# A change to a kernel

A Trainium2 kernel in raw Bass. Each change is traced through the code before it is run; then its result is given, and at the end why.

## The inputs

From the reference program:

~~~python
D_MODEL = 1024
BATCH = 1
SEQ = 512
DEPTH = 2
GRID_W = 64
Q_BLOCK = 128
RET_CHUNK = 128
NORM_EPS = 1e-6
DIFF_HEADS = 4
DIFF_HEAD_DIM = 64
DIFF_V_DIM = 2 * DIFF_HEAD_DIM
DIFF_WIDTH = DIFF_HEADS * DIFF_V_DIM
PARTIAL_ROT_DIM = DIFF_HEAD_DIM // 4
PARTIAL_ROPE_THETA = 500000.0
RET_HEADS = 4
RET_KEY_DIM = 128
RET_VAL_DIM = 128
RET_WIDTH = RET_HEADS * RET_VAL_DIM
RET_ROPE_THETA = 10000.0
GQA_Q_HEADS = 8
GQA_KV_HEADS = 2
GQA_GROUP = GQA_Q_HEADS // GQA_KV_HEADS
GQA_HEAD_DIM = 64
GQA_WIDTH = GQA_Q_HEADS * GQA_HEAD_DIM
AXIAL_DIM = GQA_HEAD_DIM // 2
AXIAL_ROPE_THETA = 10000.0
N_BRANCHES = 3
BRANCH_WIDTH = 512
D_FF = 4 * D_MODEL
IN_COLS = 7424
CTX_LEN = 256
D_MIX = D_MODEL
F_GROUPS = 4
F_GROUP_DIM = 64
F_WIDTH = F_GROUPS * F_GROUP_DIM
MLA_HEADS = 8
QK_NOPE_DIM = 64
QK_ROPE_DIM = 32
V_HEAD_DIM = 64
MLA_WIDTH = MLA_HEADS * V_HEAD_DIM
Q_LORA_RANK = 256
KV_LORA_RANK = 128
CONV_WIDTH = D_MIX - F_WIDTH - MLA_WIDTH
CONV_KERNEL = 31
N_MOD = 6
EPS = 1e-6
def setup_inputs(seed=0):
    out = dict(first_inputs(seed))
    for name, value in second_inputs(seed + 1).items():
        if name != "x":
            out[name + "_2"] = value
    return out
def setup_inputs(seed=0):
    import zlib
    import numpy as np
    out = dict(_drawn_inputs(seed))
    spreads = {}
    factors = {'diff_q_norm': 5.298,
     'diff_k_norm': 5.998,
     'diff_subln': 5.267,
     'ret_group_norm': 7.385,
     'gqa_q_norm': 8.0,
     'gqa_k_norm': 8.0,
     'ctx_2': 8.0,
     'c_ctx_2': 3.646,
     'b_mod_2': 5.203,
     'norm1_g_2': 8.0,
     'q_norm_g_2': 8.0,
     'w_uq_2': 3.764,
     'kv_norm_g_2': 8.0,
     'b_dw_2': 33.455,
     'conv_ln_g_2': 8.0,
     'conv_ln_b_2': 39.998,
     'norm2_g_2': 3.433}
    for name, (base, spread) in spreads.items():
        noise = np.random.default_rng([zlib.crc32(name.encode()), seed]).standard_normal(out[name].shape)
        drawn = base * np.exp(spread * noise) if base else spread * noise
        out[name] = __import__('jax').numpy.asarray(drawn.astype(out[name].dtype))
    for name, factor in factors.items():
        out[name] = (out[name] * factor).astype(out[name].dtype)
    return out
~~~

## The kernel

This version passes the check below. Parts that the changes do not touch are left out, as marked.

~~~python
import math
from contextlib import ExitStack
import numpy as np
import concourse.bass as bass
from concourse import mybir
F32 = mybir.dt.float32
F32R = mybir.dt.float32r
ACT = mybir.ActivationFunctionType
ALU = mybir.AluOpType
AX = mybir.AxisListType
P = 128
SEQ = 512
CTX = 256
ALL = SEQ + CTX
D = 1024
KT = D // P
DEPTH = 2
GRID_W = 64
NORM_EPS = 1e-6
HEAD_EPS = 1e-5
DIFF_HEADS, RET_HEADS, GQA_KV = 4, 4, 2
DIFF_Q, DIFF_K, DIFF_V = 0, 512, 1024
RET_Q, RET_K, RET_V, RET_G = 1536, 2048, 2560, 3072
GQA_Q, GQA_K, GQA_V = 3584, 4096, 4224
GATES = 4352
BRANCHES = 3
QUARTERS = 4
RAW = 4
PARTS = 4
TOEPLITZ = SEQ + SEQ - P
ROW = {}
# ... lines 32 to 39 left out
PARAM_ROWS = _at
MOD_COLS = 6 * KT
class Seq:
    def __init__(self):
        self.n = 0
    def __call__(self, count=1):
        self.n += count
        return self.n - count
class Step:
    def __init__(self, name, width=0, aux=None, branch=None, chunk=None, column=None, columns=None, d=None, dst=None,
                 gain=None, gate_reuse=None, h=None, hd=None, head=None, index=None, jt=None, kind=None, last=None,
                 layer=None, maps=None, n=None, norm=None, pair=None, part=None, qt=None, root=None, rope=None,
                 scale=None, score=None, slot=None, sq=None, t=None, table=None, tap=None, tile=None, tiles=None,
                 use=None, v=None, what=None):
        self.name, self.width = name, width
        self.aux, self.branch, self.chunk, self.column, self.columns, self.d = aux, branch, chunk, column, columns, d
        self.dst, self.gain, self.gate_reuse, self.h, self.hd, self.head = dst, gain, gate_reuse, h, hd, head
        self.index, self.jt, self.kind, self.last, self.layer, self.maps = index, jt, kind, last, layer, maps
        self.n, self.norm, self.pair, self.part, self.qt, self.root = n, norm, pair, part, qt, root
        self.rope, self.scale, self.score, self.slot, self.sq, self.t = rope, scale, score, slot, sq, t
        self.table, self.tap, self.tile, self.tiles, self.use, self.v = table, tap, tile, tiles, use, v
        self.what = what
def interleave(a, b):
    out, i, j = [], 0, 0
    while i < len(a) or j < len(b):
        if j >= len(b) or (i < len(a) and i * len(b) <= j * len(a)):
            out.append(a[i])
            i += 1
        else:
            out.append(b[j])
            j += 1
    return out
def flat(steps):
    return [s for item in steps for s in (item if isinstance(item, list) else [item])]
def head_schedule(layer, num):
    heads = [("gqa", 0), ("ret", 0), ("gqa", 1), ("diff", 0), ("diff", 1), ("ret", 1), ("diff", 2), ("ret", 2),
             ("diff", 3), ("ret", 3)]
    projected, attended, finished = [], [], []
    for kind, h in heads:
        hd = num["head"]()
        made, att, fin = [], [], []
        def project(use, columns, **more):
            made.append(Step("project", use=use, columns=columns, kind=kind, hd=hd, layer=layer, **more))
        def rope(dst, slot, table, gain=None):
            r = Step("rope", dst=dst, slot=slot, table=table, gain=gain, hd=hd)
            return r
        if kind == "diff":
            q = rope("q", 0, 0, ROW["diff_q_norm"] + layer)
            k = rope("k", 0, 0, ROW["diff_k_norm"] + layer)
            project("normed", DIFF_Q + P * h, rope=q)
            project("normed", DIFF_K + P * h, rope=k)
            made.append(Step("head_norm", rope=q))
            project("value", DIFF_V + P * h)
            made += [Step("rotate", rope=q), Step("head_norm", rope=k), Step("rotate", rope=k),
                     Step("value_turn", hd=hd)]
            units = [Step("score", maps=2, qt=t, hd=hd, kind=kind, h=h, layer=layer) for t in range(4)]
        elif kind == "ret":
            q, k = rope("q", 0, 1), rope("k", 0, 1)
            project("plain", RET_Q + P * h, rope=q, scale=1.0)
            project("plain", RET_K + P * h, rope=k, scale=P ** -0.5)
            made.append(Step("rotate", rope=q))
            project("value", RET_V + P * h)
            made.append(Step("rotate", rope=k))
            project("swish", RET_G + P * h)
            made.append(Step("value_turn", hd=hd))
            units = []
        else:
            q0, q1 = (rope("q", s, 2, ROW["gqa_q_norm"] + layer) for s in range(2))
            k = rope("k", 0, 2, ROW["gqa_k_norm"] + layer)
            project("normed", GQA_Q + 2 * P * h, rope=q0)
            project("normed", GQA_K + 64 * h, rope=k)
            made.append(Step("head_norm", rope=q0))
            project("value", GQA_V + 64 * h)
            made += [Step("rotate", rope=q0), Step("head_norm", rope=k)]
            project("normed", GQA_Q + 2 * P * h + P, rope=q1)
            made += [Step("rotate", rope=k), Step("value_turn", hd=hd), Step("head_norm", rope=q1),
                     Step("rotate", rope=q1)]
            units = [Step("score", maps=1, qt=t, hd=hd, kind=kind, h=h, part=j, layer=layer)
                     for j in range(4) for t in range(4)]
        if kind == "ret":
            att.append(Step("decay", h=h, layer=layer, hd=hd))
            att += [Step("ret_score", jt=t, hd=hd) for t in range(4)]
            att.append(Step("attend", hd=hd, kind=kind, h=h, layer=layer))
            fin = [Step("ret_mean", head=att[-1])]
        else:
            ahead = 1 if kind == "diff" else 2
            for unit in units[:ahead]:
                att.append([unit, Step("softmax", score=unit)])
            for n, unit in enumerate(units):
                done = [Step("weights", score=unit)]
                if n + ahead < len(units):
                    att.append(units[n + ahead])
                    done.append(Step("softmax", score=units[n + ahead]))
                att.append(done)
                if unit.qt == 3:
                    att.append(Step("attend", hd=hd, kind=kind, h=h, layer=layer,
                                    part=unit.part if kind == "gqa" else 0))
        if kind != "gqa":
            fin.append(Step("final", head=att[-1]))
        projected.append(made)
        attended.append(att)
        finished.append(fin)
    order = []
    n = len(heads)
    for i in range(n + 2):
        a = (finished[i - 2] if i >= 2 else []) + (attended[i - 1] if 1 <= i <= n else [])
        made = projected[i] if i < n else []
        if 1 <= i <= n:
            columns = range(MOD_COLS * (i - 1) // n, MOD_COLS * i // n)
            made = interleave(made, [Step("mod", layer=layer, column=c) for c in columns])
        parts = [[Step("part", index=i, head=s) for i in range(PARTS - 1)] if s.name == "project" else [] for s in made]
        order += flat(interleave(a, [step for s, before in zip(made, parts) for step in before + [s]]))
    return order
def number_steps(order, num, last):
    for s in order:
        if s.name == "part" and s.index == 0:
            s.head.chunk, s.head.tile = num["chunk"](), num["tile"]()
        elif s.name == "project":
            if s.use in ("normed", "plain"):
                s.rope.n, s.rope.tile, s.rope.normed = num["rope"](), s.tile, s.use == "normed"
            if s.use == "normed":
                s.rope.sq = num["sq"]()
            if s.use == "value":
                s.earlier_turn, last["value_tile"] = last["value_turn"], s.tile
            if s.use == "swish":
                s.swish, s.earlier_tile = num["swish"](), last["swish_tile"]
                last["swish_tile"] = s.tile
        elif s.name == "mod":
            s.chunk, s.tile = num["chunk"](), num["tile"]()
        elif s.name == "head_norm":
            s.rope.sum_aux, s.rope.root, s.rope.norm = num["aux"](), num["root"](), num["normed"]()
        elif s.name == "rotate":
            s.rope.rot_aux, s.rope.rot = num["aux"](), num["rot"]()
            s.rope.free_after = last.get(("attend", s.rope.hd - 2), -1)
            last["ropes", s.rope.hd] = s.rope.rot + 1
        elif s.name == "value_turn":
            s.turn, s.tile = num["turn"](), last["value_tile"]
            last["value_turn"] = s.turn
            s.free_after = last.get(("attend", s.hd - 2), -1)
        elif s.name == "decay":
            s.n, s.turns, s.atts = num["decay"](), num["turn"].n, num["attend"].n
        elif s.name == "score":
            if num["unit"].n % 2 and s.maps == 2:
                num["unit"]()
            s.unit, s.max = num["unit"](s.maps), num["max"](s.maps)
            s.ropes_done = last["ropes", s.hd]
        elif s.name == "softmax":
            sc = s.score
            s.earlier_turn = max([last.get(("turned", (sc.unit + m) % 4), -1) for m in range(sc.maps)])
        elif s.name == "ret_score":
            s.unit, s.att, s.decay = num["unit"](), num["attend"].n, num["decay"].n - 1
            s.ropes_done = last["ropes", s.hd]
            if s.jt == 0:
                s.decay = last["decay", s.hd]
        elif s.name == "weights":
            s.w, s.turn, s.att = num["w"](), num["turn"](), num["attend"].n
            for m in range(s.score.maps):
                last["turned", (s.score.unit + m) % 4] = s.turn
        elif s.name == "attend":
            s.att = num["attend"]()
            s.last_turn, s.last_unit = num["turn"].n - 1, num["unit"].n - 1
            last["attend", s.hd] = s.att
            if s.kind != "gqa":
                s.earlier_split = last["final"]
            if s.kind == "diff":
                s.final_sq = num["final_sq"]()
            elif s.kind == "gqa":
                s.gqa = num["gqa"]()
        elif s.name == "ret_mean":
            s.aux, s.mean = num["aux"](), num["mean"]()
            s.head.final_sq = num["final_sq"]()
        elif s.name == "final":
            s.aux, s.root, s.v = num["aux"](), num["root"](), num["split"]()
            last["final"] = s.v
        if s.name == "decay":
            last["decay", s.hd] = s.n
    return order
def gate_schedule(num):
    order, used = [], {}
    for pair in range(KT // 2):
        for n in range(BRANCHES):
            branch = Step("branch", n=n, pair=pair, chunk=num["chunk"](), aux=num["aux"](2))
            order.append(branch)
            for t in range(2):
                s = Step("gate", n=n, pair=pair, t=t, d=2 * pair + t, chunk=num["chunk"](), tile=num["tile"](),
                         branch=branch, gate_reuse=used.get(t))
                used[t] = branch.aux + t
                if n == BRANCHES - 1:
                    s.v = num["split"]()
                order.append(s)
    return order
MLA_HEADS = 8
PROBS = 3
QK = 96
IN_FOURIER, IN_Q, IN_KV, IN_KR, IN_CONV, IN_GATE = 0, 256, 512, 576, 672, 928
TAPS = 31
PAD = TAPS // 2
CONV_IN = 2 * PAD + SEQ + 2 * PAD + CTX
CONV_OUT = SEQ + 2 * PAD + CTX
def mixer_schedule(last):
    width = SEQ if last else ALL
    begin = []
    for use, column, slot in (("conv", IN_CONV, 0), ("conv_gate", IN_GATE, 0), ("conv", IN_CONV + P, 1),
                              ("conv_gate", IN_GATE + P, 1), ("fourier", IN_FOURIER, 0),
                              ("fourier", IN_FOURIER + P, 1), ("kv", IN_KV, 0), ("kr", IN_KR, 0), ("q", IN_Q, 0),
                              ("q", IN_Q + P, 1)):
        begin.append(Step("in", use=use, column=column, slot=slot, width=ALL if use in ("kv", "kr") else width))
    main = [Step("key_rotate"), Step("rank_norm", what="kv", tiles=1, width=ALL)]
    main += [Step("fourier_features", index=i) for i in range(2 if last else 3)]
    main.append(Step("rank_norm", what="q", tiles=2, width=width))
    main += [Step("fourier_positions", index=t, width=width) for t in range(2)] \
        + [Step("fourier_map", index=t, width=width) for t in range(2)]
    main += [Step("values", index=i) for i in range(3)]
    def head(h):
        return [Step("head_query", h=h, width=width), Step("head_key", h=h), Step("head_rotate", h=h, width=width)]
    main += head(0)
    late = []
    per_head = 4 if last else 6
    units = [Step("mla_score", h=h, qt=t) for h in range(MLA_HEADS) for t in range(per_head)]
    for unit in units[:2]:
        main.append([unit, Step("mla_softmax", score=unit)])
    attend = None
    for h in range(MLA_HEADS):
        early, rest = [], []
        for t in range(per_head):
            n = per_head * h + t
            steps = early if t < per_head - 2 else rest
            done = [Step("mla_weights", score=units[n])]
            ahead = []
            if n + 2 < len(units):
                ahead.append(units[n + 2])
                done.append(Step("mla_softmax", score=units[n + 2]))
            if attend:
                ahead.append(attend)
                attend = None
            steps += [ahead, done]
        attend = Step("mla_attend", h=h, width=width)
        steps = interleave(early, head(h + 1) if h + 1 < MLA_HEADS else []) + rest
        (main if h < MLA_HEADS - 2 else late).extend(steps)
    late.append(attend)
    taps = [Step("tap", tap=t) for t in range(TAPS)]
    finish = [Step("conv_mean", width=width), Step("conv_norm", width=width)] \
        + [Step("conv_map", t=t, width=width) for t in range(2)]
    return flat(begin + interleave(main, taps) + interleave(late, finish))
def number_mixer(order, num, mark):
    for s in order:
        if s.name == "in":
            s.chunk, s.tile = num["chunk"](), num["tile"]()
            if s.use == "conv_gate":
                s.conv = num["conv_in"]()
            mark[s.use, s.slot] = s.tile
        elif s.name in ("key_rotate", "head_query", "head_key", "head_rotate", "values", "fourier_features",
                        "fourier_positions", "fourier_map", "mla_score", "conv_map"):
            s.tile, s.ring = num["tile"](), num["ring"]()
            if s.name in ("fourier_map", "conv_map"):
                s.y = num["y"]()
            if s.name == "key_rotate":
                s.source = mark["kr", 0]
                s.key_rope = num["key_rope"]()
            if s.name == "head_query":
                s.ropes = num["mla_rope"].n
                mark["query"] = s.tile
            if s.name == "head_key":
                s.free_after = mark.get(("mla_attend", s.h - 2), -1)
                mark["key", s.h] = s.tile
            if s.name == "head_rotate":
                s.source, s.rope = mark["query"], num["mla_rope"]()
                s.free_after = mark.get(("mla_attend", s.h - 2), -1)
                mark["mla_rope", s.h] = s.rope
            if s.name == "mla_score":
                s.max = num["mla_unit"]()
                s.rope, s.key_tile = mark["mla_rope", s.h], mark["key", s.h]
            if s.name.startswith("fourier") or s.name == "values":
                mark[s.name, s.index] = s.tile
        elif s.name == "mla_softmax":
            s.earlier_turn = mark.get(("mla_turned", s.score.max % PROBS), -1)
        elif s.name == "rank_norm":
            s.sq, s.mid, s.root = num["sq"](s.tiles), num["mid"](), num["root"]()
            s.source = [mark[s.what, t] for t in range(s.tiles)]
            s.normed = num["rank_normed"](s.tiles)
            mark["normed", s.what] = s.normed + s.tiles
        elif s.name == "tap":
            s.conv = num["conv_in"].n
        elif s.name == "mla_weights":
            s.w, s.mid, s.att, s.made = num["mla_w"](), num["mid"](), num["mla_att"].n, num["mid_made"]()
            mark["mla_turned", s.score.max % PROBS] = s.mid
        elif s.name == "mla_attend":
            s.att, s.mid, s.y = num["mla_att"](), num["mid"].n, num["y"]()
            mark["mla_attend", s.h] = s.att
        elif s.name == "conv_mean":
            s.mid, s.conv, s.made = num["mid"](), num["conv_done"](), num["mid_made"]()
        elif s.name == "conv_norm":
            s.mid, s.root, s.conv, s.made = num["mid"](), num["root"](), num["conv_normed"](), num["mid_made"]()
    return order
class Plan:
    def __init__(self):
        num = self.num = {k: Seq() for k in (
            "max head chunk tile rope sq value swish aux root normed rot turn decay unit pair w attend final_sq "
            "conv_in mid_made conv_done conv_normed ring y key_rope mla_rope mla_unit mla_w mla_att mid rank_normed "
            "gqa mean split final gate norm norm_tile mlp_tile residual x_turn").split()}
        last = {"value_turn": -1, "swish_tile": -1, "final": -1}
        self.layers = []
        for layer in range(DEPTH):
            s = Step("layer", layer=layer)
            s.norm1 = self.norm(KT)
            s.heads = number_steps(head_schedule(layer, num), num, last)
            s.heads_split_end = num["split"].n
            s.gates = gate_schedule(num)
            s.gates_split_end, s.attends, s.gates_aux_end = num["split"].n, num["attend"].n, num["aux"].n
            s.out = self.linear(KT)
            s.norm2 = self.norm(KT)
            s.mlp = self.linear(2 * KT * QUARTERS)
            s.mlp.tile_m = num["mlp_tile"](KT * QUARTERS)
            self.layers.append(s)
        self.context_tile = num["tile"](2)
        self.param_mid = num["mid"]()
        num["mid_made"]()
        self.first_chunks, self.first_tiles = num["chunk"].n, self.context_tile
        mark, self.second = {}, []
        for layer in range(DEPTH):
            last_one = layer == DEPTH - 1
            s = Step("layer", layer=layer, last=last_one, width=SEQ if last_one else ALL)
            s.norm1 = self.norm(KT, "mid", ALL)
            s.mixer = number_mixer(mixer_schedule(last_one), num, mark)
            s.marks = dict(mark)
            s.mixed_tiles, s.mixed_atts = num["tile"].n, num["mla_att"].n
            s.out = self.linear(KT)
            s.norm2 = self.norm(KT, "mid", s.width)
            s.mlp = self.linear(2 * KT * QUARTERS)
            s.mlp.tile_m = num["mlp_tile"](KT * QUARTERS)
            self.second.append(s)
        self.final = self.norm(KT, "mid", SEQ)
        for parts, after in ((self.layers, None), (self.second, self.final)):
            for s, t in zip(parts, parts[1:] + [None]):
                s.next_norm = t.norm1 if t else after
        self.final_tile, self.final_ring = num["tile"](KT), num["ring"](KT)
        self.chunks = num["chunk"].n
        assert self.chunks % RAW == 0
    def norm(self, tiles, bank="aux", width=SEQ):
        n = self.num
        return Step("norm", tiles=tiles, width=width, sq=n["sq"](tiles), aux=n[bank](), root=n["root"](), v=n["split"](tiles),
                    chunk=n["chunk"].n, tile=n["tile"].n, norm=n["norm"]())
    def linear(self, tiles):
        n = self.num
        return Step("linear", tiles=tiles, chunk=n["chunk"](tiles), tile=n["tile"](tiles))
def constants():
    f = np.float32
    pos = np.arange(SEQ, dtype=f)
    def angles(p, dim, theta):
        inv = (f(theta) ** (-np.arange(0, dim, 2, dtype=f) / f(dim))).astype(f)
        return (p[:, None] * inv[None, :]).astype(f).astype(np.float64)
    def table(blocks):
        cos, sin = np.ones((P, SEQ)), np.zeros((P, SEQ))
        rot = np.zeros((P, P))
        for at, ang in blocks:
            n = ang.shape[1]
            for half in range(2):
                cos[at + half * n:at + (half + 1) * n] = np.cos(ang).T
                sin[at + half * n:at + (half + 1) * n] = np.sin(ang).T
            for j in range(n):
                rot[at + n + j, at + j] = -1.0
                rot[at + j, at + n + j] = 1.0
        return cos, sin, rot
    partial = angles(pos, 16, 500000.0)
    ret = angles(pos, P, 10000.0)
    row = angles(np.floor(pos / GRID_W), 32, 10000.0)
    col = angles(pos % GRID_W, 32, 10000.0)
    tables = [table([(0, partial), (64, partial)]), table([(0, ret)]),
              table([(0, row), (32, col), (64, row), (96, col)])]
    ropes = np.stack([t[i] for t in tables for i in range(2)]).astype(f)
    halves = np.kron(np.eye(2), np.ones((64, 64)))
    mats = np.stack([t[2] for t in tables] + [halves, np.ones((P, P))]).astype(f)
    x = np.arange(TOEPLITZ)[None, :] - (SEQ - P) - np.arange(P)[:, None]
    mask = np.kron(np.eye(2), np.ones((64, 1)))
    inv = (f(10000.0) ** (-np.arange(0, 16, 2, dtype=f) / f(16))).astype(f)
    ang = np.concatenate([np.floor(pos / GRID_W)[:, None] * inv, (pos % GRID_W)[:, None] * inv], axis=-1)
    ang = ang.astype(f).astype(np.float64)
    mcos, msin, mrot = np.ones((P, SEQ)), np.zeros((P, SEQ)), np.zeros((P, P))
    for half in range(2):
        mcos[64 + 16 * half:80 + 16 * half, :SEQ] = np.cos(ang).T
        msin[64 + 16 * half:80 + 16 * half, :SEQ] = np.sin(ang).T
    for j in range(16):
        mrot[80 + j, 64 + j] = -1.0
        mrot[64 + j, 80 + j] = 1.0
    w = 2 * np.pi * np.outer(np.arange(64), np.arange(64)) / 64
    features = np.concatenate([np.kron(np.eye(2), np.cos(w)), np.kron(np.eye(2), np.sin(w))], axis=1)
    w = 2 * np.pi * (np.outer(np.arange(SEQ), np.arange(SEQ)) % SEQ) / SEQ
    second = {"mla_ropes": np.stack([mcos, msin]).astype(f), "mats2": np.stack([np.ones((P, P)), mrot]).astype(f),
              "dft_features": features.astype(f), "dft_positions": np.stack([np.cos(w), -np.sin(w)]).astype(f)}
    return {**second, "ropes": ropes, "mats": mats, "lag": x.astype(f), "halves_mask": mask.astype(f)}
def build(nc, a, out):
    plan = Plan()
    ctx = ExitStack()
    with ctx:
        def sb(name, shape, dt=F32, scope=ctx):
            return scope.enter_context(nc.sbuf_tensor(name, shape, dt))
        def sem(name):
            return ctx.enter_context(nc.semaphore(name))
        wraw = sb("wraw", [P, RAW, 1024])
        whi = sb("whi", [P, 2, 1024], F32R)
        wlo = sb("wlo", [P, 2, 1024], F32R)
        ident = sb("ident", [P, P])
        ones_row = sb("ones_row", [1, P])
        one = sb("one", [P, 1])
        par = sb("par", [P, P])
        decays = sb("decays", [P, DEPTH * 2 * RET_HEADS])
        neg_lam = sb("neg_lam", [P, DEPTH])
        par_mod = sb("par_mod", [P, 2 * MOD_COLS])
        par_dw = sb("par_dw", [P, DEPTH * TAPS * 2])
        mod = sb("mod", [P, DEPTH, MOD_COLS, 2])
        silu = sb("silu", [P, KT, 2])
        silu_parts = sb("silu_parts", [P, KT, 4], F32R)
        one_scope = ExitStack()
        h = sb("h", [P, KT, SEQ], scope=one_scope)
        mats = sb("mats", [P, 5, P], scope=one_scope)
        uhi = sb("uhi", [P, KT, SEQ], F32R, one_scope)
        ulo = sb("ulo", [P, KT, SEQ], F32R, one_scope)
        bhi = sb("bhi", [P, 12, SEQ], F32R, one_scope)
        blo = sb("blo", [P, 12, SEQ], F32R, one_scope)
        mhi, mlo = bhi[:, 0:KT], blo[:, 0:KT]
        sq = sb("sq", [P, 2, SEQ], scope=one_scope)
        root = sb("root", [P, 2, SEQ], scope=one_scope)
        rawb = sb("rawb", [P, 2, SEQ], scope=one_scope)
        vst = rawb
        ropes = sb("ropes", [P, 6, SEQ], scope=one_scope)
        lag = sb("lag", [P, TOEPLITZ], scope=one_scope)
        halves_mask = sb("halves_mask", [P, 2], scope=one_scope)
        small = sb("small", [P, 16 + 8 + 4], scope=one_scope)
        negmax = sb("negmax", [P, 4], scope=one_scope)
        sums = sb("sums", [P, 4], scope=one_scope)
        inv = sb("inv", [P, 4], scope=one_scope)
        first_scope = ExitStack()
        prow = sb("prow", [P, P], scope=first_scope)
        drow = sb("drow", [1, DEPTH * 2 * RET_HEADS], scope=first_scope)
# ... lines 474 to 540 left out
        mla_ropes = sb("mla_ropes", [P, 2, SEQ])
        wuq = sb("wuq", [P, 2, MLA_HEADS * QK])
        wukv = sb("wukv", [P, 8, P])
        wfour = sb("wfour", [P, 2, 2 * P])
# ... lines 545 to 548 left out
        ps = ctx.enter_context(nc.psum_tensor("ps", [P, 8, 512], F32))
        AUX, SCORE, TURN, ATT = 2, 4, 6, 7
# ... lines 551 to 586 left out
        def bank_wait(eng, sems, n):
            if n >= 2:
                eng.wait_ge(sems[n % 2], n // 2)
        def bank_done(eng, sems, n):
            eng.wait_ge(sems[n % 2], n // 2 + 1)
        def buffer_wait(eng, s, n, depth=2):
            if n >= depth:
                eng.wait_ge(s, n - depth + 1)
        def ring(n):
            return ps[:, 2 * (n % 2):2 * (n % 2) + 2, :].rearrange("p b c -> p (b c)")
        mid = ps[:, 4:6, :].rearrange("p b c -> p (b c)")
        def pieces(width, first=0):
            return [(lo, min(lo + 512, width)) for lo in range(first, width, 512)]
        @block.sync
        def _(sp):
            sp.dma_start(xrow[:, :, :], a["x"][0].rearrange("(t p) d -> p t d", p=P)).then_inc(x_in, 16)
            def rows(name, view, at=0, width=P):
                n = view.shape[0]
                sp.dma_start(prow[ROW[name]:ROW[name] + n, at:at + width], view).then_inc(param_in, 16)
                return 1
            n = 0
            for name in ("attn_norm", "mlp_norm", "ret_group_norm", "norm1_g_2", "norm2_g_2", "q_norm_g_2",
# ... lines 609 to 625 left out
            def slot(chunk):
                if chunk >= RAW:
                    sp.wait_ge(w_split, chunk - RAW + 1)
                return chunk % RAW
            def column_chunk(chunk, w, column):
                r = slot(chunk)
                sp.dma_start(wraw[:, r, :].rearrange("p (k c) -> p k c", c=P),
                             w[:, column:column + P].rearrange("(k p) c -> p k c", p=P)).then_inc(raw_in[r], 16)
# ... lines 634 to 650 left out
            for s in plan.layers:
                l = s.layer
                for step in s.heads:
                    if step.name == "mod":
                        column_chunk(step.chunk, a["w_mod_2"][step.layer], P * step.column)
                    if step.name != "project":
                        continue
                    if step.kind == "gqa" and step.columns >= GQA_K:
                        r = slot(step.chunk)
                        src = a["w_in"][l][:, step.columns:step.columns + 64].rearrange("(k p) c -> p k c", p=P)
# ... lines 661 to 713 left out
        def _(pool):
# ... lines 715 to 722 left out
            def split(i, r):
                pool.wait_ge(raw_in[r], 16 * i + 16)
                if not isinstance(i, int) or RAW * i + r >= 2:
                    pool.wait_ge(chunk_done, RAW * i + r - 1)
                pool.tensor_tensor(whi[:, r % 2], wraw[:, r], ones, ALU.mult).then_inc(w_hi, 1)
                pool.wait_ge(w_hi, RAW * i + r + 1)
                pool.tensor_tensor(wlo[:, r % 2], wraw[:, r], whi[:, r % 2].bitcast(F32), ALU.subtract)\
                    .then_inc(w_split, 1)
            def splits(first, end):
                while first < end and first % RAW:
                    split(first // RAW, first % RAW)
                    first += 1
                with pool.Fori(first // RAW, end // RAW) as i:
                    for r in range(RAW):
                        split(i, r)
                for chunk in range(RAW * (end // RAW), end):
                    split(chunk // RAW, chunk % RAW)
            def taps(l):
                total, product = cacc[:, 1, :], tapped[:, 0:CONV_OUT]
                def weight(tap):
                    at = 2 * TAPS * l + 1 + 2 * tap
                    g = par_dw[:, at:at + 1] if isinstance(tap, int) else par_dw[:, bass.ds(at, 1)]
                    return g.broadcast_to([P, CONV_OUT])
                pool.wait_ge(conv_in, 2 * (l + 1))
                done = TAPS * l
                pool.tensor_tensor(product, cu[:, 1, 0:CONV_OUT], weight(0), ALU.mult).then_inc(tap_made, 1)
                pool.wait_ge(tap_made, done + 1)
                b = ROW["b_dw_2"] + 2 * l + 1
                pool.tensor_tensor(total, product, par[:, b:b + 1].broadcast_to([P, CONV_OUT]), ALU.add)\
                    .then_inc(tap_added, 1)
                with pool.Fori(1, TAPS) as tap:
                    pool.wait_ge(tap_added, tap + done)
                    pool.sem_inc(pool_passed, 1)
                    pool.tensor_tensor(product, cu[:, 1, bass.ds(tap, CONV_OUT)], weight(tap), ALU.mult)\
                        .then_inc(tap_made, 1)
                    pool.wait_ge(tap_made, tap + (done + 1))
                    pool.tensor_tensor(total, total, product, ALU.add).then_inc(tap_added, 1)
            for r in range(RAW):
                split(0, r)
            first = RAW
            for s in plan.second:
                end = max(step.chunk for step in s.mixer if step.name == "in") + 1
                splits(first, end)
                taps(s.layer)
                first = end
            splits(first, plan.chunks)
        @block.tensor
        def _(pe):
            def chunk_product(bank, slot, width, tile, x_hi, x_lo, ks, part=None, split=None):
# ... lines 772 to 774 left out
                for i, k in enumerate(ks):
                    if part is not None and i not in part:
                        continue
                    if split is not None:
# ... lines 779 to 781 left out
                    last = pe.matmul(bank, wls[:, i], x_hi[:, k], start=False, stop=(i == n - 1))
                return last
            pe.wait_ge(x_in, 16)
            pe.wait_ge(pool_const, 4)
# ... lines 786 to 798 left out
            def norm(n):
                pe.wait_ge(sq_used, n.sq + n.tiles)
                bank_wait(pe, aux_free, n.aux)
                pe.matmul(ps[:, AUX + n.aux % 2], mats[:, 4, :], root[:, n.root % 2], start=True, stop=True)\
                    .then_inc(norm_summed, 1)
# ... lines 804 to 930 left out
            def wide_chunk_product(out, slot, x_hi, x_lo, width, split=None):
                whs = whi[:, slot].rearrange("p (k c) -> p k c", c=P)
                wls = wlo[:, slot].rearrange("p (k c) -> p k c", c=P)
                for lo, hi in pieces(width):
                    for k in range(KT):
                        if split is not None and lo == 0:
                            pe.wait_ge(lo_ready, split + k + 1)
                        pe.matmul(out[:, lo:hi], whs[:, k], x_hi[:, k, lo:hi], start=(k == 0), stop=False)
                        pe.matmul(out[:, lo:hi], whs[:, k], x_lo[:, k, lo:hi], start=False, stop=False)
                        last = pe.matmul(out[:, lo:hi], wls[:, k], x_hi[:, k, lo:hi], start=False, stop=(k == KT - 1))
                return last
            for b in range(2):
                bank_done(pe, bank_evac, plan.first_tiles - 2 + b)
# ... lines 944 to 955 left out
            def wide_norm(n):
                pe.wait_ge(sq_used, n.sq + n.tiles)
                pe.wait_ge(mid_evac, n.aux)
                for lo, hi in pieces(n.width):
                    last = pe.matmul(mid[:, lo:hi], mats2[:, 0, :], root2[:, lo:hi], start=True, stop=True)
                last.then_inc(norm_summed, 1)
            for s in plan.second:
                wide_norm(s.norm1)
                pe.wait_ge(static_in, 64 * (s.layer + 1))
                for step in s.mixer:
# ... lines 966 to 997 left out
                    elif name == "fourier_positions":
# ... lines 999 to 1003 left out
                        for k in range(4):
                            for i in range(2):
                                last = pe.matmul(ring(step.tile)[:, 0:SEQ], pq[:, k, at + P * i:at + P * (i + 1)],
                                                 dft[:, i, k, :], start=(k == i == 0), stop=(k == 3 and i == 1))
                        if not s.last:
                            for k in range(2):
# ... lines 1010 to 1068 left out
                    elif name == "mla_attend":
# ... lines 1070 to 1082 left out
                        last.then_inc(mla_attended, 1)
                    elif name == "conv_mean":
                        pe.wait_ge(conv_summed, step.conv + 1)
                        pe.wait_ge(tap_added, TAPS * (s.layer + 1))
# ... lines 1087 to 1092 left out
                        last.then_inc(mid_done, 1)
                    elif name == "conv_norm":
                        pe.wait_ge(conv_sq, step.conv + 1)
                        pe.wait_ge(mid_evac, step.mid)
# ... lines 1097 to 1100 left out
                        last.then_inc(mid_done, 1)
                    elif name == "conv_map":
                        pe.wait_ge(conv_out, s.layer + 1)
                        bank_wait(pe, bank_evac, step.tile)
# ... lines 1105 to 1145 left out
        def _(act):
            def load_exp_and_log():
                act.preload_act_table_set("natural_log_exp_and_others")
# ... lines 1149 to 1166 left out
            def root_of(n_root, aux, count, eps, use):
                if n_root >= 2:
                    act.wait_ge(*root_uses[n_root - 2])
                root_uses[n_root] = use
                r = root[:, n_root % 2]
                act.activation(r, ps[:, AUX + aux % 2], ACT.Ln, scale=1.0 / count, bias=eps).then_inc(aux_free[aux % 2], 1)
                bank_done(act, aux_free, aux)
                act.activation(r, r, ACT.Exp, scale=-0.5).then_inc(rstd_ready, 1)
            def squares(n, first, dst, src):
                with act.Fori(0, KT // 2) as i:
                    for b in range(2):
                        tile, slot = first + b, (n.sq + b) % 2
                        act.wait_ge(bank_evac[tile % 2], i + (tile // 2 + 1))
                        act.wait_ge(sq_used, 2 * i + (n.sq + b - 1))
                        act.sem_inc(act_passed, 1)
                        act.activation(dst[:, slot:slot + 1, 0:n.width], src[:, bass.ds(2 * i + b, 1), 0:n.width],
                                       ACT.Square).then_inc(sq_ready, 1)
            def norm(n):
                act.wait_ge(norm_summed, n.norm + 1)
                root_of(n.root, n.aux, D, NORM_EPS, (v_ready, n.v + n.tiles))
                if n.chunk:
                    act.wait_ge(chunk_done, n.chunk)
                for j in range(n.tiles):
                    act.wait_ge(v_ready, n.v + j + 1)
                    act.activation(uhi[:, j], vst[:, (n.v + j) % 2], ACT.Copy).then_inc(hi_ready, 1)
# ... lines 1192 to 1313 left out
            def wide_root(n_root, mid_use, count, width, eps, use):
                act.wait_ge(*root_uses[n_root - 1])
                root_uses[n_root] = use
                r = root2[:, 0:width]
                act.activation(r, mid[:, 0:width], ACT.Ln, scale=1.0 / count, bias=eps).then_inc(mid_evac, 1)
                act.wait_ge(mid_evac, mid_use + 1)
                act.activation(r, r, ACT.Exp, scale=-0.5).then_inc(rstd_ready, 1)
            def wide_norm(n, shift=None):
                act.wait_ge(norm_summed, n.norm + 1)
                wide_root(n.root, n.aux, D, n.width, NORM_EPS, (v_ready, n.v + n.tiles))
                act.wait_ge(chunk_done, n.chunk)
                for j in range(n.tiles if shift else 0):
                    act.wait_ge(v_ready, n.v + j + 1)
                    for v, (lo, hi) in enumerate(pieces(n.width)):
                        last = act.activation(u2hi[:, j, lo:hi], vst2[:, (n.v + j) % 2, lo:hi], ACT.Identity,
                                              bias=mod[:, shift[0], shift[1] + j, v:v + 1])
                    last.then_inc(hi_ready, 1)
            def conv_parts(width):
                return [(lo, hi, lo + 2 * PAD if lo else 0) for lo, hi in pieces(width)]
            n = plan.second[0].norm1
            for b in range(2):
# ... lines 1335 to 1339 left out
            for s in plan.second:
                l = s.layer
                wide_norm(s.norm1, (l, 0))
                for step in s.mixer:
                    name, w = step.name, step.width
                    if name == "in":
                        act.wait_ge(chunk_done, step.chunk + 1)
                        src = ring(step.tile)
                        done = bank_evac[step.tile % 2]
                        if step.use == "conv":
                            act.wait_ge(conv_zero, l + 1)
                            for at, (lo, hi) in zip((PAD, SEQ + 3 * PAD), pieces(w)):
                                last = act.activation(cu[:, step.slot, at:at + hi - lo], src[:, lo:hi], ACT.Copy)
                            last.then_inc(done, 1)
                        elif step.use == "conv_gate":
                            if step.conv:
                                act.wait_ge(conv_in, step.conv)
                            act.activation(vst2[:, 0, 0:w], src[:, 0:w], ACT.Sigmoid).then_inc(done, 1)
                            load_exp_and_log()
                        else:
                            dst = {"fourier": zf[:, step.slot], "q": cq[:, step.slot], "kv": ckv, "kr": vst2[:, 1]}[step.use]
                            act.activation(dst[:, 0:w], src[:, 0:w], ACT.Copy).then_inc(done, 1)
                    elif name == "rank_norm":
                        for j in range(step.tiles):
# ... lines 1364 to 1375 left out
                    elif name == "fourier_positions":
                        act.wait_ge(ring_done, step.ring + 1)
                        act.activation(zf[:, step.index, 0:w], ring(step.tile)[:, 0:w], ACT.Copy)\
                            .then_inc(bank_evac[step.tile % 2], 1)
                    elif name in ("fourier_map", "conv_map"):
                        act.wait_ge(ring_done, step.ring + 1)
                        tile = step.index if name == "fourier_map" else 6 + step.t
# ... lines 1383 to 1419 left out
                    elif name == "mla_attend":
# ... lines 1421 to 1423 left out
                        act.activation(yhi[lo:lo + 64, 2 + step.h // 2, 0:w], src[:, 0:w], ACT.Copy).then_inc(y_hi, 1)
                    elif name == "conv_mean":
                        act.wait_ge(mid_evac, step.mid + 1)
                        for t in range(2):
                            for lo, hi, at in conv_parts(w):
                                last = act.activation(cu[:, t, lo:hi], cacc[:, t, at:at + hi - lo], ACT.Square)
                        last.then_inc(conv_sq, 1)
                    elif name == "conv_norm":
                        act.wait_ge(mid_done, step.made + 1)
                        wide_root(step.root, step.mid, 2 * P, w, NORM_EPS, (conv_y, l + 1))
# ... lines 1434 to 1467 left out
        def _(dve):
            dve.sem_inc(m_lo, 2)
            links = [0]
            def link(ins):
                links[0] += 1
                ins.then_inc(dve_linked, 1)
                dve.wait_ge(dve_linked, links[0])
# ... lines 1475 to 1502 left out
            def inverse_root(n_root):
                dve.wait_ge(rstd_ready, n_root + 1)
            def rest(n, dst, hi, v=None):
                dve.wait_ge(hi_ready, n + 1)
                dve.tensor_tensor(dst, vst[:, n % 2] if v is None else v, hi.bitcast(F32), ALU.subtract).then_inc(lo_ready, 1)
            def clear_sum(n, place):
                before = root_uses.get(n.root - (2 if place is root else 1))
                if before:
                    dve.wait_ge(*before)
                total = root[:, n.root % 2] if place is root else root2[:, 0:n.width]
                link(dve.memset(total, 0.0))
                return total
            def sum_square(n, total, squared, i, b):
                slot = (n.sq + b) % 2
                dve.wait_ge(sq_ready, 2 * i + (n.sq + b + 1))
                if not isinstance(i, int) or n.sq + b + 2 * i > 0:
                    dve.wait_ge(sq_used, 2 * i + (n.sq + b))
                dve.tensor_tensor(total, total, squared[:, slot, 0:n.width], ALU.add).then_inc(sq_used, 1)
            def norm(n, gain):
                inverse_root(n.root)
                for j in range(n.tiles):
                    buffer_wait(dve, lo_ready, n.v + j)
                    dve.scalar_tensor_tensor(vst[:, (n.v + j) % 2], h[:, j], par[:, gain + j:gain + j + 1],
                                             root[:, n.root % 2], ALU.mult, ALU.mult).then_inc(v_ready, 1)
                    if j:
                        rest(n.v + j - 1, ulo[:, j - 1], uhi[:, j - 1])
                rest(n.v + n.tiles - 1, ulo[:, n.tiles - 1], uhi[:, n.tiles - 1])
# ... lines 1530 to 1533 left out
            for s in plan.layers:
                l = s.layer
                norm(s.norm1, ROW["attn_norm"] + KT * l)
                for step in s.heads:
                    if step.name == "project" and step.use == "swish":
                        dve.wait_ge(swish_ready, step.swish + 1)
                        dve.tensor_tensor(gateb[:, step.hd % 2], gateb[:, step.hd % 2], ps[:, step.tile % 2], ALU.mult)\
# ... lines 1541 to 1591 left out
                    elif step.name == "weights":
# ... lines 1593 to 1604 left out
                        else:
                            dve.tensor_scalar(w, probs[:, us[0]], inv[:, us[0]:us[0] + 1], None, ALU.mult)\
                                .then_inc(weights_ready, 1)
                    elif step.name == "attend" and step.kind == "gqa":
                        lo = 64 * (step.part % 2)
                        tile = 8 + 2 * step.h + step.part // 2
# ... lines 1611 to 1686 left out
            def wide_inverse_root(n_root, width):
                dve.wait_ge(rstd_ready, n_root + 1)
                return root2[:, 0:width]
            def wide_norm(n, l, which):
                r = wide_inverse_root(n.root, n.width)
                def rest(j):
                    dve.wait_ge(hi_ready, n.v + j + 1)
                    for v, (lo, hi) in enumerate(pieces(n.width)):
                        shift = mod[:, l, 3 * KT * which + j, v:v + 1]
                        last = dve.scalar_tensor_tensor(u2lo[:, j, lo:hi], vst2[:, (n.v + j) % 2, lo:hi], shift,
                                                        u2hi[:, j, lo:hi].bitcast(F32), ALU.add, ALU.subtract)
                    last.then_inc(lo_ready, 1)
# ... lines 1699 to 1707 left out
            def conv_parts(width):
                return [(lo, hi, lo + 2 * PAD if lo else 0) for lo, hi in pieces(width)]
            def add_tile(s, n, j, which):
                for v, (lo, hi) in enumerate(pieces(s.width)):
                    hj = hh[:, bass.ds(j, 1), lo:hi]
                    gate = mod[:, s.layer, bass.ds(KT * which + j, 1), v:v + 1]
                    last = dve.scalar_tensor_tensor(hj, ring(n)[:, lo:hi].unsqueeze(1), gate, hj, ALU.mult, ALU.add)
                last.then_inc(bank_evac[n % 2], 1)
# ... lines 1716 to 1720 left out
            for s in plan.second:
# ... lines 1722 to 1724 left out
                for step in s.mixer:
                    name, w = step.name, step.width
                    if name == "in" and step.use == "conv_gate":
                        bank_done(dve, bank_evac, step.tile)
                        bank_done(dve, bank_evac, step.tile - 1)
# ... lines 1730 to 1746 left out
                    elif name == "rank_norm":
                        r = wide_inverse_root(step.root, w)
                        for j in range(step.tiles):
                            x = cq[:, j, 0:w] if step.what == "q" else ckv[:, 0:w]
                            g = ROW["q_norm_g_2"] + 2 * l + j if step.what == "q" else ROW["kv_norm_g_2"] + l
                            dve.scalar_tensor_tensor(x, x, par[:, g:g + 1], r, ALU.mult, ALU.mult).then_inc(rank_normed, 1)
                    elif name in ("fourier_map", "conv_map"):
                        dve.wait_ge(y_hi, step.y + 1)
                        tile = step.index if name == "fourier_map" else 6 + step.t
# ... lines 1756 to 1792 left out
                    elif name == "tap":
# ... lines 1794 to 1806 left out
                        else:
                            links[0] += 1
                            last_tap = links[0]
                            ins.then_inc(dve_linked, 1)
                    elif name == "conv_mean":
                        dve.wait_ge(mid_done, step.made + 1)
                        for t in range(2):
# ... lines 1814 to 1816 left out
                        last.then_inc(mid_evac, 1)
                    elif name == "conv_norm":
                        r = wide_inverse_root(step.root, w)
                        for t in range(2):
# ... lines 1821 to 1865 left out
SECOND_DMAS = 6
PARAM_DMAS = 11 + 2 + 1 + 8 + 4 + 4
CONST_DMAS = 4
def kernel(**inputs):
# ... lines 1870 to 1873 left out
    for name, value in {**inputs, **constants()}.items():
        value = np.ascontiguousarray(value)
        arrays[f"in_{name}"] = value
        aps[name] = nc.dram_tensor(f"in_{name}", value.shape, mybir.dt.from_np(value.dtype),
                                   kind="ExternalInput").ap()
    out = nc.dram_tensor("out", (1, SEQ, D), F32, kind="ExternalOutput").ap()
    build(nc, aps, out)
    return run_bass_kernel_spmd(nc, [arrays], core_ids=[0]).results[0]["out"]
~~~

## The check

Each version is built for the chip and then run in the instruction-level simulator with its race detector on. The run must end, and the outputs must be finite and agree with the reference within bounds. A version can fail by a data race, a semaphore race, a deadlock, NaN or inf, wrong values, a read of memory that it has not written, or a refusal by the build. The simulator fills memory that was never written with NaN and refuses most reads of bytes that still belong to an earlier tile.

## Change 1, to the kernel above

~~~diff
--- before.py
+++ after.py
@@ -230,6 +230,7 @@
     return order
 MLA_HEADS = 8
 PROBS = 3
+FINISH_HEAD = 4
 QK = 96
 IN_FOURIER, IN_Q, IN_KV, IN_KR, IN_CONV, IN_GATE = 0, 256, 512, 576, 672, 928
 TAPS = 31
@@ -254,6 +255,8 @@
         return [Step("head_query", h=h, width=width), Step("head_key", h=h), Step("head_rotate", h=h, width=width)]
     main += head(0)
     late = []
+    finish = [Step("conv_mean", width=width), Step("conv_norm", width=width)] \
+        + [Step("conv_map", t=t, width=width) for t in range(2)]
     per_head = 4 if last else 6
     units = [Step("mla_score", h=h, qt=t) for h in range(MLA_HEADS) for t in range(per_head)]
     for unit in units[:2]:
@@ -272,15 +275,15 @@
             if attend:
                 ahead.append(attend)
                 attend = None
+            if t == 2 and h >= FINISH_HEAD:
+                done.append(finish.pop(0))
             steps += [ahead, done]
         attend = Step("mla_attend", h=h, width=width)
         steps = interleave(early, head(h + 1) if h + 1 < MLA_HEADS else []) + rest
-        (main if h < MLA_HEADS - 2 else late).extend(steps)
+        (main if h < FINISH_HEAD else late).extend(steps)
     late.append(attend)
     taps = [Step("tap", tap=t) for t in range(TAPS)]
-    finish = [Step("conv_mean", width=width), Step("conv_norm", width=width)] \
-        + [Step("conv_map", t=t, width=width) for t in range(2)]
-    return flat(begin + interleave(main, taps) + interleave(late, finish))
+    return flat(begin + interleave(main, taps) + late)
 def number_mixer(order, num, mark):
     for s in order:
         if s.name == "in":
~~~

### Trace

1. Hunks in order.
 - `FINISH_HEAD = 4` adds a constant.
 - `finish` is built before the unit loop; its four steps use `mid` (PSUM banks 4 and 5), ring tiles, root2, cu, cacc and yhi.
 - `done.append(finish.pop(0))` runs at `t == 2` for `h >= 4`.
 - `main` takes heads 0 to 3 instead of 0 to 5, so taps interleave with fewer items.
 - The return becomes `interleave(main, taps) + late`.

2. Are all four steps emitted once? `MLA_HEADS` is 8, so h = 4, 5, 6, 7 pop conv_mean, conv_norm, conv_map 0 and conv_map 1. t = 2 exists for `per_head` 4 and 6. `done` is a list inside `steps`, and `flat` opens one level, which is enough. No pop meets an empty list.

3. Order in the not-last layer. `early` has 8 items and head(h+1) has 3. The interleave gives a0, query, a1, a2, key, a3, a4, a5, rotate, a6, a7. Item a5 is the t = 2 `done`: weights, softmax, conv step. In the last layer `early` has 4 items, and t = 2 falls in `rest`, after head_rotate.

4. Do the taps come before conv_mean? All 31 taps are merged into `main`, which now precedes all of `late`. Main in the last layer has about 60 items, and every tap still gets a place. Pool's side: PE conv_mean waits `conv_summed` at `step.conv + 1` and `tap_added` at `TAPS * (s.layer + 1)`, that is 31 then 62. Pool reaches 31 from one first add plus 30 loop adds. An earlier conv_mean only blocks PE longer.

5. Can that wait form a cycle? Pool's `taps` follows the splits of the "in" chunks and waits `conv_in` at 2 per layer, both given by "in" steps at the front. DVE passes its taps before late steps. Nothing in Pool's taps waits on attention, so the cycle does not exist in the printed lines.

6. Is `mid` numbered consistently? mla_weights, conv_mean and conv_norm each take `num["mid"]()` and `num["mid_made"]()` in list order. PE conv_norm waits `mid_evac` at `step.mid`, so the previous user is evacuated. At h = 4, weights(t=2) takes mid m, conv_mean m+1, weights(t=3) m+2. DVE conv_mean waits `mid_done` at `made + 1` and raises `mid_evac`; ACT waits `mid + 1` before squaring. No engine needs a later step's increment.

7. Does a shifted attend read the wrong count? `s.mid = num["mid"].n` is taken at t = 0 of the next head. The conv step at t = 2 is followed by weights for t = 3 and up, so the last mid use before an attend is still a weights step. The final attend follows weights of head 7.

8. Ring tiles: could conv_map meet two unevacuated scores? In the t = 2 group the score of n+2 comes first, then its softmax, then conv_map, so that score's softmax precedes conv_map in list order. PE waits `bank_wait(pe, bank_evac, step.tile)`, needing tile-2 evacuated. No third tile is issued against two held ones.

9. For h = 6 in layer 0, conv_map 0 sits between head_query(7) and head_rotate(7). Would it overwrite a ring source? Score tiles from a2 and a4 and the key tile already fall between them, so both ring halves were reused there before; the query cannot be living in the ring. The scratch lines are left out. Previously, late had 28 items, and conv_norm fell after the eighth, likewise just before head_rotate. Conv_norm keeps that kind of place.

10. root2: `wide_root` waits `root_uses[n_root - 1]`. Both rank_norm steps are in `main` ahead, and norm2 is after the mixer, so the order rank kv, rank q, conv, norm2 is unchanged. cu and cacc: ACT's squares overwrite cu only after `mid_evac`, which follows the PE waits on both tap sums.

11. y numbers: conv_map and mla_attend take `num["y"]` in list order. ACT raises `y_hi` and DVE waits `step.y + 1`; both walk the same list. conv_map writes tiles 6 and 7, attends write 2 to 5. The final attend stays last in y.

12. End marks: in layer 0 the last ring tile is the score issued at t = 3 of head 7, as before; in layer 1 it is conv_map 1, and the old order gave the same (after item 15, last score at item 13). `mixed_tiles` totals are unchanged.

13. No new buffer, operand or bank appears. The riskiest placement is conv_mean moved up to head 4; it is closed by `pe.wait_ge(tap_added, TAPS * (s.layer + 1))` with the `conv_summed` wait. What remains is scratch in left-out lines. The forecast is a pass.

Verdict before the run: it passes the check (chance of passing: 86 in 100).

### Result

The version passed the check.

## Why change 1 passed

A near version deadlocked:

~~~text
DeadlockException: Deadlock detected!
simulate(): machine quiescent with 35 timeline(s) still parked — deadlock:
  core 0 I-10399: parked on SemWait { wait: SyncWait { sync_type: semaphore, id: 120, ant_name: Some("bank_evac0"), wait_mode: sem_ge_imm, wait_value: Some(228), wait_reg: None }, receive_overhead_ns: 29 }
  core 0 I-1388: parked on SemWait { wait: SyncWait { sync_type: semaphore, id: 106, ant_name: Some("chunk_done"), wait_mode: sem_ge_reg, wait_value: None, wait_reg: Some("Pool_tmp_1385") }, receive_overhead_ns: 35 }
[cut]
~~~

From that version to this one:

~~~diff
--- before.py
+++ after.py
@@ -276,6 +276,6 @@
                 ahead.append(attend)
                 attend = None
-            if t == 2 or (t == 3 and h == FINISH_HEAD + 2):
-                done += finish[h - FINISH_HEAD + t - 2:h - FINISH_HEAD + t - 1] if h >= FINISH_HEAD else []
+            if t == 2 and h >= FINISH_HEAD:
+                done.append(finish.pop(0))
             steps += [ahead, done]
         attend = Step("mla_attend", h=h, width=width)
~~~

The move holds because each conv step enters the order once. `done.append(finish.pop(0))` removes what it emits: heads 4, 5, 6 and 7 at t = 2 take conv_mean, conv_norm, conv_map 0 and conv_map 1, in both layers.

The near version sliced without removing. At h = 6, t = 3 the slice is `finish[3:4]`, and at h = 7, t = 2 it is `finish[3:4]` again, so the same `Step` for conv_map 1 stands twice in the order. `number_mixer` runs `s.tile, s.ring = num["tile"](), num["ring"]()` on it twice, and the second numbers overwrite the first. Its first visit then uses a tile of head 7. PE's `bank_wait(pe, bank_evac, step.tile)` asks for the evacuation of a tile that PE itself fills only later in its own stream.

The message fits: I-10399 is parked on `bank_evac0` at 228, and the `chunk_done` wait, whose register is `Pool_tmp_1385`, is likely Pool's split starved behind it. The message does not name the step, but a count of the printed `num["tile"]` calls does: in layer 0 the second visit gives conv_map 1 tile 456, and `bank_wait` turns that into `bank_evac0` at 456 // 2 = 228. The deciding rule comes from the code: one `Step` object carries one set of numbers.

On a chip. No chip run of this version is shown, and a pass in the simulator leaves that open.

The trace in hindsight. The forecast was right. Step 2 decided it: four pops, four steps, each emitted once.
Step 8 says "In the t = 2 group the score of n+2 comes first". In the last layer at head 7, n + 2 = 32 and there are 32 units, so that group has no score or softmax; conv_map 1 simply follows the weights.
Step 12 says layer 0's last ring tile is a score "as before". Formerly conv_map 1 came after 22 of the 28 late items, and the last score was in the 22nd, so conv_map 1 was last.
Steps 9 and 10 leaned partly on left-out scratch and tap lines; the pass settles those doubts in the simulator only.

To carry over. When schedule steps are moved between lists and numbered by a walk that writes into the step object, list every (head, t) pair that emits one and confirm that each object appears exactly once in every layer. A slice that does not consume can emit the same object twice, and its first visit then waits on its later numbers.
